# Hybrid trunk: convolution gate, compressed and local attention, feed-forward block

A Trainium2 kernel in Tile, and a series of changes to it. Each change is traced through the code, then its result is given.

Each fp32 weight chunk is loaded, in most cases into a three-slot `wraw` ring, and split into a rounded part and a remainder, so that three TensorE products per tile keep near-fp32 precision in PSUM. A head phase loads the k-tiles of `x` and of the first three weight chunks cut by cut; tile chunks then feed a gated depthwise convolution and attention, whose small steps are run from hooks between matmuls. Output projection, normalisation and an up and a down product follow, and the "S" pairs of the down product use seven products in place of eight. Many tiles share one-slot tags such as "tok", "us" and "y", so a later tile takes its slot only after every access to the earlier one. Semaphores are derived from tile accesses, and slots are handed out at first writes in code order.

## The inputs

The reference program's inputs, by name, type and shape:

~~~text
x: float32 [1, 256, 2048]
rel_bias: float32 [32, 16]
mix_norm_g: float32 [1, 2048]
w_in: float32 [1, 2048, 4656]
cmp_pos: float32 [1, 2, 32, 64]
cmp_w1: float32 [1, 2, 2048, 64]
cmp_w2: float32 [1, 2, 64, 64]
conv_w: float32 [1, 31, 1024]
conv_b: float32 [1, 1024]
conv_ln_g: float32 [1, 1024]
conv_ln_b: float32 [1, 1024]
w_out: float32 [1, 2048, 2048]
ffn_norm_g: float32 [1, 2048]
w_up: float32 [1, 2048, 11264]
ffn_conv_w: float32 [1, 3, 11264]
ffn_conv_b: float32 [1, 11264]
w_down: float32 [1, 5632, 2048]
final_norm_g: float32 [2048]
~~~

## The kernel

This version passes the check below. Parts that the changes do not touch are left out, as marked.

~~~python
import math
from contextlib import ExitStack
import numpy as np
import concourse.bass as bass
import concourse.tile as tile
from concourse import mybir
from concourse._compat import with_exitstack
from concourse.masks import make_identity
F32 = mybir.dt.float32
F32R = mybir.dt.float32r
AF = mybir.ActivationFunctionType
OP = mybir.AluOpType
PSUM = bass.MemoryType.PSUM
P = 128
T = 256
D = 2048
KD = D // P
HD = 64
NCONV = 1024
TAPS = 31
FF = 5632
NFT = FF // P
NCMP = 15
NC0 = 7
EPS = 1e-6
BIG = 1e30
OUT_ORDER = ((0, 0), (1, 0), (2, 0), (0, 1), (1, 1), (2, 1), (3, 0), (3, 1), (0, 2), (0, 3), (1, 2), (1, 3),
             (2, 2), (2, 3), (3, 2), (3, 3))
OUT_K = [(b, i) for b in "ac" for i in range(8)]
CW = 2048
POOLED = (5, 32)
SLOT = {(0, 0): 0, (1, 1): 1, (1, 0): 2, (0, 1): 3}
KINDS = ("DDDDSSDSSSDSSDSSSDSSDD",
         "DDSDSSDSSSDSSDSSSDSSDD")
SPAIRS = [p for p in range(22) if "S" in KINDS[0][p] + KINDS[1][p]]
CUTS = ((0, 1), (1, 2), (2, 4), (4, 5), (5, 6), (6, 8), (8, 10), (10, 12), (12, 14), (14, 16))
THIRD = {1: (0, 2), 2: (2, 4), 4: (4, 6)} | {5 + i: (6 + 2 * i, 8 + 2 * i) for i in range(5)}
EARLY = 4
def head_of_slot(s):
    i, r = divmod(s, 2)
    return (i // 4) * 8 + r * 4 + i % 4
@with_exitstack
def hybrid_trunk(ctx: ExitStack, tc: tile.TileContext, a: dict, out: bass.AP):
    nc = tc.nc
    consts = ctx.enter_context(tc.tile_pool(name="consts", bufs=1))
    wpool = ctx.enter_context(tc.tile_pool(name="w", bufs=3))
    psum = ctx.enter_context(tc.tile_pool(name="ps", bufs=1, space=PSUM))
    bank = [psum.tile([P, 512], F32, name=f"bank{i}") for i in range(8)]
    UP_BANKS = bank[2:] + bank[:2]
# ... lines 50 to 52 left out
    for n in range(22):
        chunks.append((a["w_t"][n], CW))
    for kh in range(2):
        chunks.append((a["w_v"][kh], CW))
    for kq in range(4):
        chunks.append((a["w_vg"][kq], 4 * 304))
    for n in range(22, 30):
        chunks.append((a["w_t"][n], CW))
    for qr, g in OUT_ORDER:
        chunks.append((a["w_o"][qr, g], CW))
    for m in range(NFT // 2):
        for part in range(2):
            for kh in range(2):
                chunks.append((a["w_u"][m, part, kh], CW))
    for h in range(2):
        for k2 in range(NFT // 2):
            chunks.append((a["w_d"][h, k2], CW))
    down0 = len(chunks) - NFT
    kinds = {down0 + i: k for i, k in enumerate(KINDS[0] + KINDS[1])}
    NR, NB, LA = 3, 3, 2
    st = {"dma": 3, "split": 3, "use": 0}
    raws, parts, pieces = {}, {}, []
    late, lows, late_pool, far_sums = [], [], [], {}
    clock = {"pe": 0.0, "dve": 0.0}
    def w_dma():
        c = st["dma"]
        if c >= len(chunks):
            return
        st["dma"] += 1
        src, n = chunks[c]
        if c in kinds and c - down0 > 3 and (c - down0) % 4 == 3:
            raws[c] = late_pool[0].tile([P, CW], F32, name="wraw4", bufs=1)
        else:
            raws[c] = wpool.tile([P, CW], F32, name="wraw", bufs=NR)
        if c in far_sums:
            n = 1536
            nc.sync.dma_start(raws[c][:, n:], far_sums[c])
        for lo, hi in ((0, n // 2), (n // 2, n)) if c == 3 else ((0, n),):
            nc.sync.dma_start(raws[c][:, lo:hi], src[:, lo:hi])
    def w_pump(count=99):
        for _ in range(min(count, len(pieces))):
            pieces.pop(0)()
    def sub_split(hi, lo, src):
        nc.scalar.activation(hi, src, AF.Copy)
        return lambda: nc.vector.tensor_sub(lo, src, hi.bitcast(F32))
    def down_split(c):
        for f in lows[:]:
            f()
        lows.clear()
        raw = raws.pop(c)
        if (c - down0) % 4 == 3:
            h = late_pool[0].tile([P, CW], F32R, name="wh4", bufs=1)
            l = late_pool[0].tile([P, CW], F32R, name="wl4", bufs=1)
        else:
            h = wpool.tile([P, CW], F32R, name="wh", bufs=NB)
            l = wpool.tile([P, CW], F32R, name="wl", bufs=NB)
        if kinds[c] == "D":
            parts[c] = (h, l)
            sub_split(h, l, raw)()
            for _ in range(2 if c == down0 + 4 else 1):
                w_dma()
            return
        xh = mixp.tile([P, CW], F32R, name="xh", tag="xt", bufs=4)
        xl = mixp.tile([P, CW], F32R, name="xl", tag="xt", bufs=4)
        parts[c] = (h, l, xh, xl)
        x = late_pool[0].tile([P, 1536], F32, name="sums", bufs=1)
        raw_low = sub_split(h, l, raw)
# ... lines 120 to 123 left out
        raw_low()
        for _ in range(2 if c == down0 + 4 else 1):
            w_dma()
        lows.append(sub_split(xh[:, :1536], xl[:, :1536], x))
    def w_split(cuts):
        c = st["split"]
        if c >= len(chunks):
            return
        st["split"] += 1
        if c in kinds:
            return down_split(c)
        n = chunks[c][1]
        raw = raws.pop(c)
        h = wpool.tile([P, CW], F32R, name="wh", bufs=NB)
        l = wpool.tile([P, CW], F32R, name="wl", bufs=NB)
        parts[c] = (h, l)
        def high(sl):
            nc.scalar.activation(h[:, sl], raw[:, sl], AF.Copy)
        pooled = POOLED[0] <= c < POOLED[1]
        def low(sl, last):
            (nc.gpsimd if pooled else nc.vector).tensor_sub(l[:, sl], raw[:, sl], h[:, sl].bitcast(F32))
            if not pooled:
                clock["dve"] += 0.0011 * n / cuts
            if last:
                w_dma()
        cut = [slice(i * n // cuts, (i + 1) * n // cuts) for i in range(cuts)]
        for i in range(0, cuts, 2):
            pieces.extend(lambda sl=sl: high(sl) for sl in cut[i:i + 2])
            pieces.extend(lambda sl=sl: low(sl, sl is cut[-1]) for sl in cut[i:i + 2])
    def w_next(cuts=1, ahead=LA):
# ... lines 154 to 163 left out
        if cuts == 1 or POOLED[0] <= st["split"] - 1 < POOLED[1]:
            w_pump()
        now = late[:]
        late.clear()
        if now:
            clock["dve"] = max(clock["dve"], clock["pe"])
        for f in now:
            f()
        return parts.pop(c)
    def mm3(ps, wh, wl, xh, xl, first, last):
        nc.tensor.matmul(ps, wh, xh, start=first, stop=False)
        nc.tensor.matmul(ps, wh, xl, start=False, stop=False)
        nc.tensor.matmul(ps, wl, xh, start=False, stop=last)
        clock["pe"] += 0.36
    def mm_down(ps, xh, xl, wh, wl, first, last):
        if last or ps.shape[-1] < 512:
            return mm_rows(ps, xh, xl, wh, wl, first, last)
        nc.tensor.matmul(ps, xh, wh, start=first, stop=False)
        nc.tensor.matmul(ps[:, :256], xl, wh[:, :256], start=False, stop=False)
        nc.tensor.matmul(ps, xh, wl, start=False, stop=False)
        nc.tensor.matmul(ps[:, 256:], xl, wh[:, 256:], start=False, stop=False)
        clock["pe"] += 0.7
    def mm_rows(ps, xh, xl, wh, wl, first, last):
        nc.tensor.matmul(ps, xh, wh, start=first, stop=False)
        nc.tensor.matmul(ps, xh, wl, start=False, stop=False)
        nc.tensor.matmul(ps, xl, wh, start=False, stop=last)
        clock["pe"] += 0.7
    ident = consts.tile([P, P], F32, name="ident")
    make_identity(nc, ident)
    ones = consts.tile([P, P], F32, name="ones")
    nc.vector.memset(ones, 1.0)
    inv_c = consts.tile([P, P], F32, name="inv_c")
    nc.vector.memset(inv_c, 1.0 / NCONV)
    half = consts.tile([P, 1], F32, name="half")
    nc.vector.memset(half, -0.5)
    ffn_g = consts.tile([P, KD], F32, name="ffn_g")
    def mean_of(pool, parts_, count, acc=EPS):
        for p_ in parts_:
            ms = pool.tile([P, 1], F32, name="ms", bufs=4)
            nc.vector.tensor_scalar(ms, p_, 1.0 / count, acc, op0=OP.mult, op1=OP.add)
            acc = ms
        return acc
    def rstd_of(pool, parts_, count, acc=EPS):
        r = pool.tile([P, 1], F32, name="rstd", bufs=2)
        nc.gpsimd.tensor_tensor(r, mean_of(pool, parts_, count, acc), half, op=OP.pow)
        return r
    def norm_evac(src, k, g):
        nc.scalar.activation(xt_h[k], src, AF.Copy, scale=g[:, k:k + 1])
        nc.vector.scalar_tensor_tensor(xt_l[k], src, g[:, k:k + 1], xt_h[k].bitcast(F32),
                                       op0=OP.mult, op1=OP.subtract)
    x_rows = a["x"].rearrange("(t p) d -> p t d", p=P)
    mixp = ctx.enter_context(tc.tile_pool(name="mix", bufs=1))
    xt = [mixp.tile([P, 4, 2, T], F32R, name="xt", bufs=4) for _ in range(4)]
    xt_h, xt_l = [[xt[k // 4][:, k % 4, i] for k in range(KD)] for i in range(2)]
    rB = mixp.tile([P, T], F32, name="rB")
    with ExitStack() as mx:
        ap = mx.enter_context(tc.tile_pool(name="ap", bufs=1))
        wk = mx.enter_context(tc.tile_pool(name="wk", bufs=2))
        oh = ap.tile([33, 512], F32, name="oh", tag="oh")
        rbn = ap.tile([33, 16], F32, name="rbn")
        cw = ap.tile([P, 8, TAPS + 3], F32, name="cw")
        w1 = ap.tile([P, 16, 2, HD], F32, name="w1", tag="w1")
        w2 = ap.tile([P, HD], F32, name="w2")
        def load_small():
            nc.sync.dma_start(oh, a["onehot"])
            nc.sync.dma_start(rbn[:32], a["rel_slots"])
            nc.sync.dma_start(cw, a["conv_vecs"])
        ha = mixp.tile([P, KD + 8 * 512], F32, name="ha", tag="x2")
        raw2 = wpool.tile([P, CW], F32, name="wraw", bufs=NR)
        hb4 = [ap.tile([P, 4 * 512], F32, name=f"hb{i}", tag=tg) for i, tg in enumerate(("mah", "mal"))]
        mix_g = ha[:, :KD]
        heads, at = [], KD
        for n, (lo, hi) in enumerate(CUTS):
            w = 512 * (hi - lo)
            tile_, c0 = (ha, at) if hi <= 8 else (hb4[lo // 4 - 2], lo % 4 * 512)
            d0 = 0 if n == 0 else c0
            nc.sync.dma_start(tile_[:, d0:c0 + w], a["head"][:, at - c0 + d0:at + w])
            heads.append([tile_[:, c0 + i * w // 4:c0 + j * w // 4] for i, j in ((0, 2), (2, 3), (3, 4))])
            at += w
            if n in THIRD:
                sl = slice(*[k * P for k in THIRD[n]])
                nc.sync.dma_start(raw2[:, sl], a["w_t"][0, :, sl])
        for _ in range(2):
            w_dma()
        xr = [ap.tile([P, D], F32, name=f"xr{t}", tag=tg) for t, tg in enumerate(("y", "us"))]
        def load_rows():
            for t in range(2):
                nc.sync.dma_start(xr[t], x_rows[:, t])
            load_small()
        nc.scalar.dma_start(ffn_g, a["vecs"][:, :KD])
        warm = wk.tile([P, 2], F32, name="rv", bufs=1)
        nc.scalar.activation(warm, ones[:, :2], AF.Sigmoid)
        for _ in range(10):
            nc.tensor.matmul(bank[0][:, :P], ones, ones, start=True, stop=True)
        for c in range(3):
            parts[c] = (wpool.tile([P, CW], F32R, name="wh", bufs=NB), wpool.tile([P, CW], F32R, name="wl", bufs=NB))
        def head_split(c, sl, raw):
            h, l = parts[c]
            nc.scalar.activation(h[:, sl], raw, AF.Copy)
            nc.vector.tensor_sub(l[:, sl], raw, h[:, sl].bitcast(F32))
        def x_high(xk, k):
            nc.scalar.activation(xt_h[k], xk, AF.Copy, scale=mix_g[:, k:k + 1])
        def x_low(xk, k):
            nc.vector.scalar_tensor_tensor(xt_l[k], xk, mix_g[:, k:k + 1], xt_h[k].bitcast(F32),
                                           op0=OP.mult, op1=OP.subtract)
        for n, ((lo, hi), (xc, *wc)) in enumerate(zip(CUTS, heads)):
            xs = [(xc[:, (k - lo) * T:(k - lo + 1) * T], k) for k in range(lo, hi)]
            sl = slice(lo * P, hi * P)
            if n < EARLY:
                h, l = parts[0]
# ... lines 274 to 279 left out
                head_split(1, sl, wc[1])
            else:
                for xk in xs:
                    x_high(*xk)
                    x_low(*xk)
                for c, raw in enumerate(wc):
                    head_split(c, sl, raw)
            if n in THIRD:
                sl = slice(*[k * P for k in THIRD[n]])
                head_split(2, sl, raw2[:, sl])
        ssq = ap.tile([P, 2, 2], F32, name="ssq")
        rc = ap.tile([P, 2], F32, name="rc")
        xdg = ap.tile([P, 2, P], F32, name="xdg", tag="kT")
        sq = ap.tile([P, D], mybir.dt.bfloat16, name="sq", tag="tok")
        sqd = ap.tile([P, D // 2], mybir.dt.bfloat16, name="sqd", tag="vt")
        def x_rstd():
            for t, i in ((0, 0), (0, 1), (1, 0)):
                sl = slice(i * 1024, (i + 1) * 1024)
                nc.scalar.activation(sq[:, sl], xr[t][:, sl], AF.Square, accum_out=ssq[:, t, i:i + 1])
            for t in range(2):
                ms = mean_of(wk, [ssq[:, t, i:i + 1] for i in range(2)], D)
                nc.gpsimd.tensor_tensor(rc[:, t:t + 1], ms, half, op=OP.pow)
                if t == 0:
                    nc.vector.tensor_tensor_reduce(out=sqd, in0=xr[1][:, 1024:], in1=xr[1][:, 1024:], scale=1.0,
                                                   scalar=0.0, op0=OP.mult, op1=OP.add, accum_out=ssq[:, 1, 1:2])
                nc.vector.tensor_scalar_mul(xdg[:, t], ident, rc[:, t:t + 1])
        def x_spread():
            for t in range(2):
                nc.tensor.matmul(bank[7][:, t * P:(t + 1) * P], ones, xdg[:, t], start=True, stop=True)
            nc.scalar.activation(rB, bank[7][:, :T], AF.Copy)
        def load_cmp():
            nc.scalar.dma_start(w1, a["cmp_w1"])
            nc.scalar.dma_start(w2, a["cmp_w2"])
            nc.scalar.dma_start(tok[:, :, 4, :16], a["cmp_pos"])
        scratch = nc.dram_tensor("rel_scratch", (16, 384), F32, kind="Internal").ap()
        CU0 = P - 32
        alive = ap.tile([P, 1], F32, name="alive")
        wb = mixp.tile([P, 16, T], F32, name="wb", tag="x2")
        def tab_neg():
            nc.vector.memset(rbn[32:33], BIG)
            nc.scalar.activation(rbn[:32], rbn[:32], AF.Copy, scale=-1.0)
        def tab_rel():
            pr = bank[4]
            nc.tensor.matmul(pr[:16, :384], rbn, oh[:, P:], start=True, stop=True)
            rtab = wk.tile([16, 384], F32, name="rtab", tag="e", bufs=6)
            nc.vector.tensor_copy(rtab, pr[:16, :384])
            nc.scalar.dma_start(scratch, rtab)
        def tab_load():
            nc.scalar.dma_start(wb, bass.AP(tensor=scratch.tensor, offset=scratch.offset,
                                            ap=[[1, P], [384, 16], [1, T]]))
        ma_h = ap.tile([P, 8, T], F32R, name="ma_h", tag="mah")
        ma_l = ap.tile([P, 8, T], F32R, name="ma_l", tag="mal")
# ... lines 332 to 354 left out
        def hook(i, ticks={}):
# ... lines 356 to 365 left out
            for f in () if first else due:
                f()
            if not side and cbst["glu"] and "b" not in cf:
                conf_steps()
        def tile_chunk(ps, ticks={}):
            wh, wl = w_next(2)
            for kt in range(KD):
                if kt % 4 == 2:
                    hook(kt // 4, ticks)
                sl = slice(kt * P, (kt + 1) * P)
                mm3(ps, wh[:, sl], wl[:, sl], xt_h[kt], xt_l[kt], kt == 0, kt == KD - 1)
        PADT = TAPS - 1 + T
        y = ap.tile([P, 8, T], F32, name="y", tag="y")
        free = [bank[6][:, :T], bank[7][:, :T]]
        cf = {}
        def taps(j):
            acc = []
            def first():
                acc.append(free.pop(0))
                nc.scalar.activation(acc[0], us[:, j, TAPS - 1:], AF.Identity,
                                     scale=cw[:, j, TAPS - 1:TAPS], bias=cw[:, j, TAPS:TAPS + 1])
            def tap(k):
                last = k == TAPS - 2
                nc.vector.scalar_tensor_tensor(y[:, j] if last else acc[0], us[:, j, k:k + T], cw[:, j, k:k + 1], acc[0],
                                               op0=OP.mult, op1=OP.add)
                if last:
                    free.append(acc[0])
                    y_sum(j)
            def y_sum(j):
# ... lines 395 to 398 left out
                out = bank[7][:, T:] if cf["n"] < 8 else wk.tile([P, T], F32, name="ys", tag="sg")
                nc.vector.tensor_add(out, cf["y"], y[:, j])
                cf["y"] = out
                clock["dve"] += 0.4
            side.append([first] + [lambda k=k: tap(k) for k in range(TAPS - 1)])
        steps.extend([lambda: None] * 19 + [tab_neg] + [lambda: None] * 6 + [tab_rel, lambda: None, tab_load]
                     + [lambda: None] * 6 + [load_cmp])
        def glu_gate(gb):
            sg = wk.tile([P, T], F32, name="sg")
            nc.vector.tensor_mul(sg, gb, rB)
            nc.scalar.activation(sg, sg, AF.Sigmoid)
            clock["dve"] += 0.4
            return sg
        def glu(j, ab, sg):
            nc.vector.tensor_mul(ab, ab, rB)
            nc.vector.tensor_mul(us[:, j, TAPS - 1:], ab, sg)
            clock["dve"] += 0.8
            taps(j)
        for j in range(8):
            gb, ab = [b[:, :T] for b in bank[2 * (j if j < 3 else (j + 1) % 2):][:2]]
            if j == 0:
                st["use"] = 3
                ps3 = gb, ab, bank[2][:, :T]
                for n, cut in enumerate(CUTS):
                    if n < EARLY:
                        for c, i, j in ((0, 0, 0), (0, 1, 0), (1, 0, 0), (0, 0, 1), (1, 0, 1), (1, 1, 0)):
                            for k in range(*cut):
                                nc.tensor.matmul(ps3[c], parts[c][i][:, k * P:(k + 1) * P], (xt_h, xt_l)[j][k],
                                                 start=k + i + j == 0, stop=False)
                                clock["pe"] += 0.12
                    for c, (lo, hi) in ((0, cut), (1, cut), (2, THIRD.get(n, (0, 0)))):
                        wh, wl = parts[c]
                        for k in range(lo, hi) if c == 2 or n >= EARLY else ():
                            sl = slice(k * P, (k + 1) * P)
                            mm3(ps3[c], wh[:, sl], wl[:, sl], xt_h[k], xt_l[k], k == 0, k == KD - 1)
                for c in range(3):
                    parts.pop(c)
                w_split(2)
                w_pump()
                load_rows()
                w_split(2)
                w_pump()
                first = gb, ab
                steps[:1] = [x_rstd]
                continue
            if j == 2:
                tok = ap.tile([P, 2, 5, P], F32, name="tok", tag="tok")
                nc.gpsimd.memset(tok[:, :, 4], 0.0)
                us = ap.tile([P, 8, PADT], F32, name="us", tag="us")
                nc.gpsimd.memset(us[:, :, :TAPS - 1], 0.0)
            if j > 1:
                tile_chunk(gb)
            if j == 2:
                x_spread()
                sg = [glu_gate(first[0][0])]
                late.append(lambda sg=sg: (glu(0, first[0][1], sg[0]), clock.update(dve=clock["dve"] + 1.5)))
                steps[:0] = [lambda: glu(1, first[1][1], glu_gate(first[1][0]))]
            if j == 1:
                tile_chunk(ab)
                first = first, (gb, ab)
            else:
                sg = []
                late.append(lambda gb=gb, sg=sg: sg.append(glu_gate(gb)))
                tile_chunk(ab)
                late.append(lambda j=j, ab=ab, sg=sg: glu(j, ab, sg[0]))
        late.append(lambda: cbst.update(glu=True))
        def conf_sum(name, src):
            cf[name] = wk.tile([P, T], F32, name=name, tag="sg")
            nc.vector.tensor_reduce(cf[name], src.rearrange("p j t -> p t j"), axis=mybir.AxisListType.X, op=OP.add)
        def conf_mean(t):
            nc.tensor.matmul(cf["b"][:, t * P:(t + 1) * P], inv_c, cf["y"][:, t * P:(t + 1) * P], start=True, stop=True)
        def conf_var():
            for t in range(2):
                for i, name in enumerate(("s0", "s1")):
                    nc.tensor.matmul(cf["v"][:, t:t + 1], cf[name][:, t * P:(t + 1) * P], inv_c[:, :1],
                                     start=i == 0, stop=i == 1)
        def conf_diag(cols):
            cf["d"] = wk.tile([P, 2, P], F32, name="dg", tag="sg")
            for t in range(2):
                nc.vector.tensor_scalar_mul(cf["d"][:, t], ident, cols[:, t:t + 1])
        def conf_spread(t):
            nc.tensor.matmul(cf["b"][:, t * P:(t + 1) * P], ones, cf["d"][:, t], start=True, stop=True)
            if t:
                cf["done"] = True
        def conf_apply(op, j0, n=4):
            nc.vector.tensor_tensor(y[:, j0:j0 + n], y[:, j0:j0 + n], cf["b"][:, None].to_broadcast([P, n, T]), op=op)
        def conf_sq(j0):
            cf["s"] = ap.tile([P, 4, T], F32, name="s2", tag="tok")
            nc.scalar.activation(cf["s"], y[:, j0:j0 + 4], AF.Square)
        def conf_rstd():
            rv = wk.tile([P, 2], F32, name="rv", bufs=1)
            nc.vector.tensor_scalar(rv, cf["v"], EPS, None, op0=OP.add)
            for t in range(2):
                nc.gpsimd.tensor_tensor(rv[:, t:t + 1], rv[:, t:t + 1], half, op=OP.pow)
            conf_diag(rv)
        def conf_swish(j0):
            for j in range(j0, j0 + 4):
                nc.scalar.activation(y[:, j], y[:, j], AF.Silu, scale=cw[:, j, TAPS + 1:TAPS + 2],
                                     bias=cw[:, j, TAPS + 2:TAPS + 3])
        def conf_split(j0):
            if j0 == 0:
                cf["o"] = (ap.tile([P, 8, T], F32R, name="mc_h", tag="us"), ap.tile([P, 8, T], F32R, name="mc_l", tag="mc_l"))
            sl = slice(j0, j0 + 4)
            nc.scalar.activation(cf["o"][0][:, sl], y[:, sl], AF.Copy)
            nc.vector.tensor_sub(cf["o"][1][:, sl], y[:, sl], cf["o"][0][:, sl].bitcast(F32))
        def conf_steps():
            cf["at"] = clock["dve"]
            cf["b"], cf["v"] = bank[7][:, T:], bank[6][:, 384:386]
            conf.extend((
# ... lines 508 to 515 left out
        for n in range(4):
            kv, i = divmod(n, 2)
            kb = bank[n]
            tile_chunk(kb[:, :T])
            clock["dve"] = max(clock["dve"], clock["pe"])
            for r in range(2):
                src = kb[64 * r:64 * r + 64, :T].rearrange("p (u e) -> p e u", e=2)
                for e in range(2):
                    dst = tok[64 * e:64 * e + 64, kv, 2 * i + r]
                    rbe = rB[64 * r:64 * r + 64].rearrange("p (u e) -> p e u", e=2)[:, e]
                    nc.vector.tensor_mul(dst, src[:, e], rbe)
                    clock["dve"] += 0.3
        kc = ap.tile([P, 2, 2, 16], F32, name="kc")
        nc.gpsimd.memset(kc, 0.0)
        vc_h, vc_l = [ap.tile([P, 2, 2, 2, HD], F32R, name=n) for n in ("vc_h", "vc_l")]
# ... lines 531 to 533 left out
        def cmp_in():
            for i in range(16):
                for kv in range(2):
                    nc.tensor.matmul(bank[4][64 * kv:64 * kv + 64, :75], w1[:, i, kv], tok[:, kv, :, i:i + 113:8],
                                     start=i == 0, stop=i == 15)
                clock["pe"] += 0.2
        def cmp_sig(kv):
            h = slice(64 * kv, 64 * kv + 64)
            ph = bank[4][h, :75]
            hb = wk.tile([P, 1], F32, name="hb")
            nc.vector.tensor_copy(hb[h], ph[:, 60:61])
            if kv == 0:
                cm["sgm"] = wk.tile([P, 60], F32, name="sgm", bufs=1)
# ... lines 547 to 549 left out
        def cmp_silu(kv):
            h, ph, hb, sgm = cm[kv]
            cm[kv] = hd = wk.tile([P, 4, 32], F32, name="hd", tag="q32")
# ... lines 553 to 578 left out
        k_h = ap.tile([P, 2, 2, 2, T], F32R, name="k_h", tag="mc_l")
        k_l = ap.tile([P, 2, 2, 2, T], F32R, name="k_l", tag="kT")
# ... lines 581 to 600 left out
        vt = ap.tile([P, 2, 2, 2, 2, HD], F32, name="vt")
        def v_evac(t, br, src):
            nc.scalar.activation(vt[:, t, br], src.rearrange("p (q r d) -> p q r d", q=2, r=2), AF.Copy,
                                 scale=rc[:, t:t + 1])
        gates = ap.tile([P, 3, 16, 2], F32, name="gates")
# ... lines 606 to 643 left out
        qs = ap.tile([P, 4, 2, T], F32R, name="qs", tag="w1")
        q32, split_q = {}, set()
        def q_evac(i, bank):
            q32[i] = wk.tile([P, T], F32, name="q32", tag="q32", bufs=2)
            nc.vector.scalar_tensor_tensor(q32[i], bank[:, :T], -(HD ** -0.5), rB, op0=OP.mult, op1=OP.mult)
            clock["dve"] += 1.3
        def q_split(i):
            for r in range(2):
                h = slice(64 * r, 64 * r + 64)
                nc.scalar.activation(qs[h, i % 4, r], q32[i][h], AF.Copy)
            behind.append(lambda: q_low(i))
        def q_low(i):
            for r in range(2):
                h, o = slice(64 * r, 64 * r + 64), slice(64 - 64 * r, 128 - 64 * r)
                nc.vector.tensor_sub(qs[o, i % 4, r], q32[i][h], qs[h, i % 4, r].bitcast(F32))
            split_q.add(i)
        pct = ap.tile([P, 4, T], F32R, name="pct", tag="oh")
        pcb = ap.tile([P, 2, 4, 32], F32R, name="pcb")
        nc.gpsimd.memset(pcb.bitcast(F32)[:, :, :, NCMP:], 0.0)
        def cmp_scores(m):
            cm["b"] = bank[1] if m < 3 else bank[7][:, T:]
            for t in range(2):
                for g in range(2):
                    nc.tensor.matmul(cm["b"][:, (2 * t + g) * 32:(2 * t + g + 1) * 32],
                                     q32[2 * m + g][:, t * P:(t + 1) * P],
                                     kc[:, m // 2].rearrange("p r n -> p (r n)"), start=True, stop=True)
        def cmp_exp(m):
            cm["e"] = e = wk.tile([P, 2, 4, NCMP], F32, name="ec", tag="sg")
# ... lines 672 to 677 left out
            mn = wk.tile([P, 2, 4], F32, name="mnc", bufs=1)
            nc.vector.tensor_reduce(mn, e, axis=mybir.AxisListType.X, op=OP.min)
            nc.vector.tensor_sub(e, e, mn[:, :, :, None].to_broadcast([P, 2, 4, NCMP]))
        def cmp_raise(m):
            nc.scalar.activation(cm["e"], cm["e"], AF.Exp, scale=-1.0)
        def cmp_probs(m):
            e = cm["e"]
            sm = wk.tile([P, 2, 4], F32, name="smc", bufs=1)
# ... lines 686 to 698 left out
        def cmp_branch(m):
            steps[:0] = [lambda f=f: f(m) for f in
                       ((lambda m: None, cmp_scores, cmp_exp, cmp_raise, cmp_probs, lambda m: None, cmp_tr) if m < 3 else
                        (cmp_scores, cmp_exp, cmp_raise, cmp_probs, lambda m: None, cmp_tr))]
        units = [(i, r, br) for i in range(8) for r in range(2) for br in range(2)]
        US = {}
        def st_bank(n):
            hh = n // 2
            return bank[2][:, hh % 2 * T:(hh % 2 + 1) * T], bank[4 + hh % 2]
# ... lines 708 to 716 left out
        def st_min(n):
            i, r, br = units[n]
            e = wk.tile([P, 384], F32, name="e", bufs=6)
            mn = wk.tile([P, 2], F32, name="mn", bufs=4)
# ... lines 721 to 727 left out
        def st_exp(n):
            e, mn = US[n]
            if n % 2 == 0:
                US["l"] = wk.tile([P, 2, 2], F32, name="lsum", bufs=4)
# ... lines 732 to 736 left out
        def st_rec(n):
            i, r, br = units[n]
            if br == 0:
                lsum = US[n][1]
                nc.vector.reciprocal(lsum, lsum)
                nc.vector.tensor_mul(lsum, lsum, gates[:, 1:, 2 * i + r])
        def st_scale(n):
            i, r, br = units[n]
            e, lsum = US[n]
            for t, (lo, hi, _) in enumerate(HALVES):
                nc.gpsimd.tensor_scalar_mul(e[:, lo:hi], e[:, lo:hi], lsum[:, br, t:t + 1])
        def st_pt(n):
            return bank[6 if n % 2 else 3][:, :384]
        def st_transpose(n):
            e, pt = US[n][0], st_pt(n)
            for b in range(3):
                nc.tensor.matmul(pt[:, b * P:(b + 1) * P], e[:, b * P:(b + 1) * P], ident, is_transpose=True,
                                 start=True, stop=True)
        def st_evac(n):
            es = wk.tile([P, 384], F32, name="es", bufs=5)
            nc.scalar.activation(es, st_pt(n), AF.Copy)
            US[n] = es
# ... lines 759 to 777 left out
        def st_high(n):
            if n % 4 == 3:
                nc.scalar.activation(ma_h[:, n // 4], bank[7][:, :T], AF.Copy)
        def st_low(n):
            if n % 4 == 3:
                nc.vector.tensor_sub(ma_l[:, n // 4], bank[7][:, :T], ma_h[:, n // 4].bitcast(F32))
        tick = {"n": 0}
        NU = len(units)
        DEEP = 8
        HALVES = ((0, P, P), (P, 384, 0))
# ... lines 788 to 799 left out
        TICKS = {0: {}, 1: {2: 1, 3: 1}, 2: {0: 1, 1: 1, 2: 1, 3: 1}, 3: {0: 1, 1: 1, 2: 2, 3: 2}, 4: {0: 1, 1: 1, 2: 1}}
        def q_out(i):
            q_evac(i, bank[i % 2])
            behind.append(lambda: q_split(i))
            if i % 2:
                cbst["q"] = i // 2 + 1
                cmp_branch(i // 2)
# ... lines 807 to 811 left out
        ss2 = mixp.tile([P, 2, 4], F32, name="ss2")
        sq2 = ap.tile([P, 512], mybir.dt.bfloat16, name="sq2", tag="tok")
# ... lines 814 to 827 left out
        def out_resid(qr, t):
            xq = x2[:, t, qr * 512:(qr + 1) * 512]
            nc.vector.tensor_add(xq, ob[qr][t], xq)
            nc.scalar.activation(sq2, xq, AF.Square, accum_out=ss2[:, t, qr:qr + 1])
        def x2_at(k):
            return ob[k // 4 % 3][k % 2][:, (k // 2 % 2) * T:(k // 2 % 2 + 1) * T]
        def x2_tr(qr, t):
            for k in range(4 * qr, 4 * qr + 4):
                nc.tensor.matmul(x2_at(k)[:, t * P:(t + 1) * P], x2[:, t, k * P:(k + 1) * P], ident,
                                 is_transpose=True, start=True, stop=True)
        def x2_evac(k):
            norm_evac(x2_at(k), k, ffn_g)
        for n, (qr, g) in enumerate(OUT_ORDER):
# ... lines 841 to 843 left out
            if n == 2:
                x2 = mixp.tile([P, 2, D], F32, name="x2")
# ... lines 846 to 872 left out
        def x2_rstd(t):
            if t == 0:
                dg.append(fu.tile([P, 2, P], F32, name="dg2", bufs=1))
            r2 = rstd_of(mixp, [ss2[:, t, 3:4]], D, acc[t])
            nc.vector.tensor_scalar_mul(dg[0][:, t], ident, r2)
        def x2_spread():
            for t in range(2):
                nc.tensor.matmul(bank[4][:, t * P:(t + 1) * P], ones, dg[0][:, t], start=True, stop=True)
            nc.scalar.activation(rB, bank[4][:, :T], AF.Copy)
    with ExitStack() as fx:
        fp = fx.enter_context(tc.tile_pool(name="fp", bufs=1))
        fw = fx.enter_context(tc.tile_pool(name="fw", bufs=2))
        up_only = ExitStack()
        fu = up_only.enter_context(tc.tile_pool(name="fu", bufs=2))
        fcw = fu.tile([P, 2 * NFT, 4], F32, name="fcw", bufs=1)
        nc.scalar.dma_start(fcw, a["vecs"][:, KD:].rearrange("p (t k) -> p t k", k=4))
        gh_all = fp.tile([P, NFT, 2, P], F32R, name="gh")
        gfin = fp.tile([P, D], F32, name="gfin")
# ... lines 891 to 893 left out
        spill = fx.enter_context(tc.tile_pool(name="spill", bufs=1, space=bass.MemoryType.DRAM))
        gl_far = [spill.tile([P, 8, P], F32, name=f"glf{q}") for q in range(NFT // 4)]
        gs_far = [[spill.tile([P, 4, P], F32, name=f"gsf{i}{n}") for n in "hl"] for i in range(len(SPAIRS))]
        gn = {"n": 0}
        PAIRS = KINDS[0] + KINDS[1]
        def g_load():
            n = gn["n"]
            gn["n"] += 1
            if n >= NFT // 2:
                return
            q = n % (NFT // 4)
            gl = fw.tile([P, 8, P], F32R, name="gl", bufs=2)
            nc.gpsimd.dma_start(gl.bitcast(F32), gl_far[q])
            gq.append((gh_all[:, 4 * q:4 * q + 4].rearrange("p k a t -> p (k a) t"), gl))
        def sum_load(u):
            if u < len(PAIRS) and PAIRS[u] == "S":
                sq.append([late_pool[0].tile([P, 4, P], F32R, name=n, bufs=2) for n in ("gsh", "gsl")])
                for near, far in zip(sq[-1], gs_far[SPAIRS.index(u % 22)]):
                    nc.gpsimd.dma_start(near.bitcast(F32), far)
        def g_sums(b):
            s = fu.tile([P, 4, P], F32, name="gs", bufs=1)
            nc.gpsimd.tensor_sub(s[:, :2], b[:, :1].to_broadcast([P, 2, P]), b[:, 1:3])
            nc.gpsimd.tensor_sub(s[:, 2], s[:, 1], b[:, 1])
            nc.gpsimd.tensor_add(s[:, 3], b[:, 3], s[:, 2])
            return s
        sums_todo = []
        for c in sorted(c for c in kinds if kinds[c] == "S"):
            src, far = chunks[c][0], spill.tile([P, 512], F32, name=f"sum{c - down0}")
            far_sums[c] = far
            sums_todo.append([lambda far=far, src=src, i=i: nc.gpsimd.dma_start(
                far, src[:, i * 512:(i + 1) * 512], **({"accum_op": OP.add} if i else {})) for i in (0, 1, 3)])
        def sum_steps():
            for q in sums_todo[2::-1]:
                if len(q) == 3 and any(len(r) == 3 for r in sums_todo[:sums_todo.index(q)]):
                    continue
                q.pop(0)()
            while sums_todo and not sums_todo[0]:
                sums_todo.pop(0)
        stages = []
        def up_out(m, part, banks, ya):
            us_, ys = [], []
            def join():
                for i in range(2):
                    u = fu.tile([P, T], F32, name="u", bufs=4)
# ... lines 938 to 941 left out
            def three_taps():
                for i in range(2):
                    c = part * NFT + 2 * m + i
                    yt = fu.tile([P, T], F32, name="yt", bufs=8)
# ... lines 946 to 954 left out
            def gate():
                g32 = fu.tile([P, 4, P], F32, name="g32", bufs=1)
# ... lines 957 to 963 left out
            def g_high():
                gl = fu.tile([P, 4, P], F32R, name="glt", bufs=1)
                low.append(sub_split(gh_all[:, 2 * m:2 * m + 2].rearrange("p k a t -> p (k a) t"), gl, g[0]))
                far.append((gl_far[m // 2][:, 4 * (m % 2):4 * (m % 2) + 4], gl))
                if m in SPAIRS:
                    gsh, gsl = [fu.tile([P, 4, P], F32R, name=n, bufs=1) for n in ("gsht", "gslt")]
                    low.append(sub_split(gsh, gsl, g[1]))
                    far.extend(zip(gs_far[SPAIRS.index(m)], (gsh, gsl)))
            def g_low():
                for f in low:
                    f()
                for there, here in far:
                    nc.gpsimd.dma_start(there, here.bitcast(F32))
            stages.append([join, three_taps] + [gate, g_high, g_low] * part)
        def up_stages():
            for q in list(stages):
                q.pop(0)()
                if not q:
                    stages.remove(q)
        for t in range(2):
            x2_rstd(t)
        between = {(0, 1): lambda: x2_tr(3, 0), (0, 8): w_pump, (0, 9): lambda: x2_tr(3, 1),
                   (0, 10): lambda: (x2_evac(12), x2_evac(13)),
                   (0, 12): lambda: (x2_evac(14), x2_evac(15)), (1, 8): x2_spread}
        for m in range(NFT // 2):
            ya = {}
            if m == NFT // 2 - 1:
                for _ in range(2):
                    g_load()
            for part in range(2):
                bk = UP_BANKS[2 * ((2 * m + part) % 4):][:2]
                for kh in range(2):
                    wh, wl = [w.rearrange("p (k c) -> p k c", c=256) for w in w_next(1 if m + part + kh else 2)]
                    up_stages()
                    for n, (k, i) in enumerate((k, i) for k in range(8) for i in range(2)):
                        kt = kh * 8 + k
                        sl = slice(i * P, (i + 1) * P)
                        nc.tensor.matmul(bk[i], wh[:, k, sl], xt[kt // 4][:, kt % 4].rearrange("p a t -> p (a t)"),
                                         start=kt == 0, stop=False)
                        nc.tensor.matmul(bk[i][:, :T], wl[:, k, sl], xt_h[kt], start=False, stop=kt == KD - 1)
                        if m + part == 0 and (kh, n) in between:
                            between.pop((kh, n))()
                up_out(m, part, bk, ya)
                sum_steps()
        NQ = NFT // 4
        ss3 = fp.tile([P, 2, 5], F32, name="ss3")
        sq3 = fp.tile([P, 512], mybir.dt.bfloat16, name="sq3")
        out_rows = out.rearrange("(t p) d -> p t d", p=P)
        names = {(0, 0): 2, (0, 1): 3, (1, 0): 4, (1, 1): 8}
        def products(kind, j):
            if kind == "D":
                return [(names[t, n], 4 * j + 2 * k + 1 - t, SLOT[k, n])
                        for t in range(2) for k in range(2) for n in range(2)]
            b = 4 * j
            return [(2, b + 3, 2), (1, b + 1, 0), (3, 11, 1), (6, 10, 3), (7, 8, 4), (5, 9, 5), (4, b + 2, 6)]
        def run_todo(n):
            for _ in range(min(n, len(todo))):
                todo.pop(0)()
        def down_pair(h, p, g, j, nb):
            kind = KINDS[h][p]
            if j == 0 and h + p:
                g_load()
            if not late_pool:
# ... lines 1027 to 1029 left out
                late_pool.append(fx.enter_context(tc.tile_pool(name="fd", bufs=1)))
            run_todo(5 if 22 * h + p == 21 else 4)
            sum_load(22 * h + p + 2)
            ws = w_next()
            if kind == "S":
                gsum = sq.pop(0)
            for name, gi, w in products(kind, j):
                left[h, name] -= 1
                wh, wl = [v[:, w % 4 * 512:(w % 4 + 1) * 512] for v in ws[w // 4 * 2:][:2]]
                xh, xl = [v[:, gi % 8] for v in (g if gi < 8 else gsum)]
                mm_down(nb[name], xh, xl, wh, wl, (h, name) not in begun, left[h, name] == 0)
                begun.add((h, name))
        def combine(h, nb):
            x = {k: x2[:, k[0], h * 1024 + k[1] * 512:h * 1024 + (k[1] + 1) * 512] for k in names}
            s = {}
            def alloc():
                t = late_pool[0].tile([P, 1536], F32, name="cuv", tag="sums", bufs=1)
                s.update({n: t[:, i * 512:(i + 1) * 512] for i, n in enumerate("cuv")})
                nc.scalar.activation(s["c"], nb[1], AF.Copy)
            add, sub = nc.vector.tensor_add, nc.vector.tensor_sub
# ... lines 1050 to 1053 left out
        def first_add(nb, t, n):
            xq = x2[:, t, n * 512:(n + 1) * 512]
            nc.vector.tensor_add(xq, nb[names[t, n]], xq)
        def first_half(t, n):
            xq = x2[:, t, n * 512:(n + 1) * 512]
            nc.scalar.activation(sq3[:, :512], xq, AF.Square, accum_out=ss3[:, t, n:n + 1])
            nc.vector.tensor_mul(xq, xq, gfin[:, n * 512:(n + 1) * 512])
        LAST = ((0, 512), (512, 768), (768, 1024))
# ... lines 1062 to 1115 left out
def _buckets():
    n = np.arange(256)
    large = 16 + (np.log(np.maximum(n, 1).astype(np.float32) / np.float32(16))
                  / np.float32(math.log(8.0)) * np.float32(16)).astype(np.int32)
    return np.where(n < 16, n, np.minimum(large, 31))
def _onehot():
    b = _buckets()
    oh = np.zeros((33, 512), np.float32)
    for z in range(512):
        d = min(z - 255, 255)
        oh[b[d] if d >= 0 else 32, z] = 1.0
    return oh
# ... lines 1128 to 1131 left out
    def cols(c0, n, w=w3):
        return w[..., c0:c0 + n].transpose(0, 2, 1, 3).reshape(2, P, 8 * n)
# ... lines 1134 to 1147 left out
    def wide(w):
        k2 = w.shape[0] // (2 * P)
        w = w.reshape(k2, 2, P, 2, 2, 512)
        w = np.stack([w[:, k, :, :, n] for k, n in sorted(SLOT, key=SLOT.get)], 3)
        return ca(w.transpose(2, 0, 1, 3, 4).reshape(2, k2, P, 2048))
# ... lines 1153 to 1176 left out
def kernel(**inputs):
# ... lines 1178 to 1183 left out
    for name, v in arrays.items():
        feed[f"in_{name}"] = v
        aps[name] = nc.dram_tensor(f"in_{name}", v.shape, mybir.dt.from_np(v.dtype), kind="ExternalInput").ap()
    out = nc.dram_tensor("out_0", (T, D), F32, kind="ExternalOutput").ap()
# ... lines 1188 to 1192 left out
~~~

## The check

Each version is built for the chip and then run in the instruction-level simulator with its race detector on. The run must end, and the outputs must be finite and agree with the reference within bounds. A version can fail by a data race (a PSUM bank conflict among them), a semaphore race, a deadlock, NaN or inf, wrong values, a read of memory that it has not written, or a refusal by the build. The simulator fills memory that was never written with NaN and refuses most reads of bytes that still belong to an earlier tile. Tile gives a tile its slot at its first write; tiles of one tag take their slots in the order in which the code first writes them, while other ready work may be reordered; a deadlock over slots is found when the kernel is built.

## Change 1, to the kernel above

~~~diff
--- before.py
+++ after.py
@@ -34,7 +34,7 @@
          "DDSDSSDSSSDSSDSSSDSSDD")
 SPAIRS = [p for p in range(22) if "S" in KINDS[0][p] + KINDS[1][p]]
 CUTS = ((0, 1), (1, 2), (2, 4), (4, 5), (5, 6), (6, 8), (8, 10), (10, 12), (12, 14), (14, 16))
-THIRD = {1: (0, 2), 2: (2, 4), 4: (4, 6)} | {5 + i: (6 + 2 * i, 8 + 2 * i) for i in range(5)}
+THIRD = {1: (0, 2), 2: (2, 4), 4: (4, 6), 5: (6, 8), 9: (8, 16)}
 EARLY = 4
 def head_of_slot(s):
     i, r = divmod(s, 2)
~~~

`THIRD` now brings in k-tiles 8 to 15 of `raw2` with one load, one `head_split` and one run of matmuls at the last cut, in place of four spread over cuts 6 to 9. Two things are to be checked: whether the ranges in `THIRD` cover every k-tile of `raw2` exactly once with `start` first and `stop` last, and whether `parts[2]` and `xt_h`/`xt_l` are written before each `mm3` that reads them.

The ranges are (0, 2), (2, 4), (4, 6), (6, 8) and (8, 16), at cuts 1, 2, 4, 5 and 9. They join end to end and make 16 = `KD` k-tiles, so the `raw2[:, sl]` loads fill 2048 columns once. The matmul loop reads the same `THIRD`: `k == 0` falls at cut 1 and `k == KD - 1` at cut 9, one start and one stop. A start clears the written-bits of its whole bank on the 32-partition quadrants that its output touches, as the Trainium skill's page "PSUM — Partial Sum Buffer" states; `ps3[2]` lies in `bank[2]`, while `gb` and `ab` are in banks 0 and 1, so no open group loses its bits.

The moved k-tiles 8 to 15 belong to cuts 6 to 9, whose `x_high` and `x_low` stand in the `else` branch. At cut 9 `head_split(2, sl, raw2[:, sl])` follows them and writes columns 1024 to 2047 of `parts[2]`. All of this is coded before the `j == 0` matmuls, so every `mm3` finds written operands. `raw2` keeps one `wraw` slot and the two `w_dma` calls take the other two of `NR` = 3.

Verdict: it passes the check.

Result: the version passed the check.

## Change 2, to the kernel above

This one passes the check and is taken as given; a later change starts from it.

~~~diff
--- before.py
+++ after.py
@@ -87,8 +87,7 @@
         if c in far_sums:
             n = 1536
             nc.sync.dma_start(raws[c][:, n:], far_sums[c])
-        for lo, hi in ((0, n // 2), (n // 2, n)) if c == 3 else ((0, n),):
-            nc.sync.dma_start(raws[c][:, lo:hi], src[:, lo:hi])
+        nc.sync.dma_start(raws[c][:, :n], src[:, :n])
     def w_pump(count=99):
         for _ in range(min(count, len(pieces))):
             pieces.pop(0)()
~~~

## Change 3, on top of change 2

~~~diff
--- before.py
+++ after.py
@@ -80,14 +80,8 @@
             return
         st["dma"] += 1
         src, n = chunks[c]
-        if c in kinds and c - down0 > 3 and (c - down0) % 4 == 3:
-            raws[c] = late_pool[0].tile([P, CW], F32, name="wraw4", bufs=1)
-        else:
-            raws[c] = wpool.tile([P, CW], F32, name="wraw", bufs=NR)
-        if c in far_sums:
-            n = 1536
-            nc.sync.dma_start(raws[c][:, n:], far_sums[c])
-        nc.sync.dma_start(raws[c][:, :n], src[:, :n])
+        raws[c] = wpool.tile([P, CW], F32, name="wraw", bufs=NR)
+        nc.sync.dma_start(raws[c][:, :n], src)
     def w_pump(count=99):
         for _ in range(min(count, len(pieces))):
             pieces.pop(0)()
@@ -108,8 +102,7 @@
         if kinds[c] == "D":
             parts[c] = (h, l)
             sub_split(h, l, raw)()
-            for _ in range(2 if c == down0 + 4 else 1):
-                w_dma()
+            w_dma()
             return
         xh = mixp.tile([P, CW], F32R, name="xh", tag="xt", bufs=4)
         xl = mixp.tile([P, CW], F32R, name="xl", tag="xt", bufs=4)
~~~

`w_dma` now puts every chunk whole into the `wraw` ring, without `wraw4` or the `far_sums` load, and the "D" branch issues one `w_dma`. Two things are to be checked: whether columns 1536 onward of `raw` hold what `down_split` and `products` expect for an "S" chunk, and whether three `wraw` slots can serve the two `w_dma` calls left at `down0 + 4`.

`far_sums[c]` is a `[P, 512]` tile built from `i in (0, 1, 3)`: a plain store of weight slot 0, then slots 1 and 3 added with `accum_op`. The code it starts from put that sum into columns 1536 to 2047 of `raws[c]`. Now `src` fills them, so they hold slot 3 alone. `sub_split(h, l, raw)` passes this on to `h` and `l`, and `products` for "S" has `(6, 10, 3)`: `w` = 3 selects `h[:, 1536:2048]`, to be multiplied by `s[:, 2]` of `g_sums`. Each such product lacks `s[:, 2]` times (slot 0 + slot 1). The sums are still stored to DRAM and never read. "D" pairs want plain slot 3 and stay right.

`KINDS[0][4]` is "S", so the shortened "D" branch never met `down0 + 4`. There two calls load `down0 + 6` and `down0 + 7`; they reuse the slots of `down0 + 3` and `down0 + 4`, whose splits are coded before them. Three slots suffice.

`KINDS` holds 12 and 13 "S" pairs, so in 25 of 44 pairs product 6 is wrong and the outputs are finite but wrong.

Verdict: it gives wrong values.

Result: the version gave wrong values.

~~~text
output 0 (1, 256, 2048): relative error 3.812e-01 (under 2e-2 is asked for); farthest at (0, 23, 797): -3.466801881790161 for 54.94462203979492
~~~

## Change 4, to the kernel above

~~~diff
--- before.py
+++ after.py
@@ -245,9 +245,10 @@
                 nc.sync.dma_start(raw2[:, sl], a["w_t"][0, :, sl])
         for _ in range(2):
             w_dma()
-        xr = [ap.tile([P, D], F32, name=f"xr{t}", tag=tg) for t, tg in enumerate(("y", "us"))]
+        xr = []
         def load_rows():
-            for t in range(2):
+            for t, tg in enumerate(("y", "us")):
+                xr.append(ap.tile([P, D], F32, name=f"xr{t}", tag=tg))
                 nc.sync.dma_start(xr[t], x_rows[:, t])
             load_small()
         nc.scalar.dma_start(ffn_g, a["vecs"][:, :KD])
@@ -441,11 +442,6 @@
                 first = gb, ab
                 steps[:1] = [x_rstd]
                 continue
-            if j == 2:
-                tok = ap.tile([P, 2, 5, P], F32, name="tok", tag="tok")
-                nc.gpsimd.memset(tok[:, :, 4], 0.0)
-                us = ap.tile([P, 8, PADT], F32, name="us", tag="us")
-                nc.gpsimd.memset(us[:, :, :TAPS - 1], 0.0)
             if j > 1:
                 tile_chunk(gb)
             if j == 2:
@@ -454,6 +450,10 @@
                 late.append(lambda sg=sg: (glu(0, first[0][1], sg[0]), clock.update(dve=clock["dve"] + 1.5)))
                 steps[:0] = [lambda: glu(1, first[1][1], glu_gate(first[1][0]))]
             if j == 1:
+                tok = ap.tile([P, 2, 5, P], F32, name="tok", tag="tok")
+                nc.gpsimd.memset(tok[:, :, 4], 0.0)
+                us = ap.tile([P, 8, PADT], F32, name="us", tag="us")
+                nc.gpsimd.memset(us[:, :, :TAPS - 1], 0.0)
                 tile_chunk(ab)
                 first = first, (gb, ab)
             else:
~~~

The `xr` tiles are now created inside `load_rows`, and `tok` and `us` are created and partly cleared at `j == 1`, before `tile_chunk(ab)`, instead of at `j == 2`. Two things are to be checked: whether the reads of `xr[1]` in `x_rstd` come before the first write of `us`, and whether `sq` is written and finished with before `tok` takes their shared slot.

`x_rstd` is reached only through `steps[:1] = [x_rstd]`, and hooks inside `tile_chunk` run the steps. After the `continue` of `j == 0`, the first such call is `tile_chunk(ab)` at `j == 1`, and both memsets now stand above it. So `us` is first written, in code order, before the reads of `xr[1]`, which holds the single "us" slot from `load_rows` on. Creating `xr` there changes nothing, as the slot came with the load anyway. The memset of `us` must wait for the `AF.Square` on `xr[1]`.

That activation writes `sq`, which shares the one slot of tag "tok" with `tok`. The memset `nc.gpsimd.memset(tok[:, :, 4], 0.0)` is coded first, so `tok` takes the slot and `sq` waits for its release. `tok` is released after its last access, and its later writes include `nc.vector.tensor_mul(dst, src[:, e], rbe)`, which reads `rB`. `rB` comes from `x_spread`, that from `xdg`, `rc` and `ssq`, and `ssq` from the same activations that write `sq`. `sq` waits for `tok`, `tok` for `rB`, `rB` for `sq`; `us` waits behind them. The circle is closed when the kernel is built.

Verdict: it deadlocks.

Result: the version deadlocked.

~~~text
DeadlockException: Deadlock detected!
Tile us_418 (needed by I-419, InstMemset from kernel.py::456) is waiting for a slot of tag 'us' (without tag= or offset=, a tile's tag is its name) of pool 'ap' (bufs=1); all of that tag's slots are held by xr1_403.
Tile sq_242 (needed by I-434, InstActivation from kernel.py::299) is waiting for a slot of tag 'tok' of pool 'ap' (bufs=1); all of that tag's slots are held by tok_416.
Tile wraw_498 (needed by I-499, InstDMACopy from kernel.py::91) is waiting for a slot of tag 'wraw' (without tag= or offset=, a tile's tag is its name) of pool 'w' (bufs=3); all of that tag's slots are held by wraw_399, wraw_414, wraw_426.
If the tiles on a line above must be live at the same time, raise bufs= for their tag or give some of them another tag.
  line 1188, in kernel: with tile.TileContext(nc) as tc:
~~~
